# A change to a kernel

A Trainium2 kernel in raw Bass. Each change is traced through the code before it is run; then its result is given, and at the end why.

## The inputs

From the reference program:

~~~python
D_MODEL = 1024
BATCH = 1
SEQ = 256
DEPTH = 2
N_HEADS = 8
HEAD_DIM = D_MODEL // N_HEADS
ROT_DIM = HEAD_DIM // 4
ROPE_THETA = 500000.0
D_FF = ((8 * D_MODEL // 3 + 255) // 256) * 256
MOBA_BLOCK = 256
MOBA_TOPK = 3
MOBA_Q_CHUNK = 64
SB_Q_BLOCK = 128
N_A_LAYERS = DEPTH // 2
N_B_LAYERS = DEPTH - N_A_LAYERS
DEEPNORM_ALPHA = (2.0 * DEPTH) ** 0.25
DEEPNORM_BETA = (8.0 * DEPTH) ** -0.25
LN_EPS = 1e-5
N_SUB = 3
NEG_INF = -1e30
kernel_name = 'yoco_moba_stickbreak_macaron_deepnorm_adaln'
_drawn_inputs = setup_inputs
def setup_inputs(seed: int = 0) -> dict:
    key = jax.random.key(seed)
    ks = jax.random.split(key, 14)
    d, f = D_MODEL, D_FF
    nrm = jax.random.normal
    return {
        'x': nrm(ks[0], (BATCH, SEQ, d), jnp.float32),
        'c': nrm(ks[1], (BATCH, d), jnp.float32),
        'w_ada': nrm(ks[2], (DEPTH, d, 3 * N_SUB * d), jnp.float32) * (0.1 * d ** -0.5),
        'b_ada': nrm(ks[3], (DEPTH, 3 * N_SUB * d), jnp.float32) * 0.01,
        'ln_g': 1.0 + 0.02 * nrm(ks[4], (DEPTH, N_SUB, d), jnp.float32),
        'ln_b': 0.02 * nrm(ks[5], (DEPTH, N_SUB, d), jnp.float32),
        'w_ffn_in': nrm(ks[6], (DEPTH, 2, d, 2 * f), jnp.float32) * d ** -0.5,
        'w_ffn_out': nrm(ks[7], (DEPTH, 2, f, d), jnp.float32) * (f ** -0.5 * DEEPNORM_BETA),
        'w_qkv_a': nrm(ks[8], (N_A_LAYERS, d, 3 * d), jnp.float32) * d ** -0.5,
        'w_q_b': nrm(ks[9], (N_B_LAYERS, d, d), jnp.float32) * d ** -0.5,
        'w_kv_ada': nrm(ks[10], (d, 2 * d), jnp.float32) * (0.1 * d ** -0.5),
        'b_kv_ada': nrm(ks[11], (2 * d,), jnp.float32) * 0.01,
        'w_kv_b': nrm(ks[12], (d, 2 * d), jnp.float32) * d ** -0.5,
        'w_o': nrm(ks[13], (DEPTH, d, d), jnp.float32) * (d ** -0.5 * DEEPNORM_BETA),
    }
def setup_inputs(seed=0):
    import zlib
    import numpy as np
    out = dict(_drawn_inputs(seed))
    spreads = {}
    factors = {'b_ada': 8.0, 'b_kv_ada': 8.0}
    for name, (base, spread) in spreads.items():
        noise = np.random.default_rng([zlib.crc32(name.encode()), seed]).standard_normal(out[name].shape)
        drawn = base * np.exp(spread * noise) if base else spread * noise
        out[name] = __import__('jax').numpy.asarray(drawn.astype(out[name].dtype))
    for name, factor in factors.items():
        out[name] = (out[name] * factor).astype(out[name].dtype)
    return out
~~~

## The kernel

This version passes the check below. Parts that the changes do not touch are left out, as marked.

~~~python
import math
from contextlib import ExitStack
import numpy as np
import concourse.bass as bass
from concourse import mybir
F32 = mybir.dt.float32
F32R = mybir.dt.float32r
BF16 = mybir.dt.bfloat16
ACT = mybir.ActivationFunctionType
ALU = mybir.AluOpType
AX = mybir.AxisListType
P = 128
D = 1024
SEQ = 256
KT = D // P
TT = SEQ // P
HEADS = 8
DH = D // HEADS
ROT = DH // 4
# ... lines 20 to 26 left out
CH = 2048
RAW = 6
STAGED = 8
# ... lines 30 to 47 left out
UNITS = len(ORDER)
# ... lines 49 to 57 left out
        (unit(1, 6), unit(1, 7), 4)]
GATE_OF = [unit(0, 2), unit(0, 5), unit(0, 8), unit(1, 2), unit(1, 5), unit(1, 8)]
# ... lines 60 to 65 stand in the diff
    0, 128, 256, 384, 512, 640, 896, 1152)
C_ALL = 1280
# ... lines 68 to 71 left out
def build(nc, x, c, w_ada, b_ada, ln_g, ln_b, w_ffn_in, w_ffn_out, w_qkv_a, w_q_b,
          w_kv_ada, b_kv_ada, w_kv_b, w_o, consts, out):
    ctx = ExitStack()
    with ctx:
        def sb(name, shape, dt=F32):
            return ctx.enter_context(nc.sbuf_tensor(name, shape, dt))
        def sem(name):
            return ctx.enter_context(nc.semaphore(name))
        raw = sb("raw", [P, RAW, CH])
# ... lines 81 to 85 left out
        x_sb = sb("x_sb", [P, TT, D])
        hT_hi = sb("hT_hi", [P, KT, SEQ], F32R)
        hT_lo = sb("hT_lo", [P, KT, SEQ], F32R)
# ... lines 89 to 94 left out
        b_row = sb("b_row", [P, D])
# ... lines 96 to 99 left out
        modT = sb("modT", [P, UNITS, KT])
# ... lines 101 to 106 left out
        sd = sb("sd", [P, TT])
        rstd = sb("rstd", [P, TT])
# ... lines 109 to 125 left out
        cos_t = cst[0:ROT, C_COS:C_COS + SEQ]
        sin_t = cst[0:ROT, C_SIN:C_SIN + SEQ]
# ... lines 128 to 134 left out
        z = qT[:, :, :].rearrange("p (t h) s -> p t (h s)", t=TT)
        h_fulls = [h_full[:, :, :], tmp[:, 0:1024].rearrange("p (k t) -> p k t", k=KT)]
        psum = ctx.enter_context(nc.psum_tensor("psum", [P, 8, 512], F32))
        gu = [psum[:, 0, :], psum[:, 1, :]]
        misc = [psum[:, 2, :], psum[:, 3, :]]
        misc2 = psum[:, 2:4, :].rearrange("p b n -> p (b n)")
# ... lines 141 to 156 stand in the diff
        c_in = sem("c_in")
        rows_in = sem("rows_in")
# ... lines 159 to 162 left out
        ln_row_in = sem("ln_row_in")
        turned = sem("turned")
        h_act = sem("h_act")
        h_dve = sem("h_dve")
        h_hi_ready = sem("h_hi_ready")
        h_lo_ready = sem("h_lo_ready")
# ... lines 169 to 179 left out
        sd_ready = sem("sd_ready")
        xn_ready = sem("xn_ready")
        x_ready = sem("x_ready")
        out_done = sem("out_done")
# ... lines 184 to 197 left out
        expn_done = sem("expn_done")
        ln1p_done = sem("ln1p_done")
# ... lines 200 to 205 stand in the diff
        def ada_view(w):
            return w.rearrange("(p k) n -> p k n", k=8)
        def columns_chunk(w, start):
            return [rows_by_tile(w)[:, half * 4:half * 4 + 4, bass.ds(start, 256)] for half in range(2)]
        def inner_chunk(w, start):
            return [rows_by_tile(w)[:, :, bass.ds(start + half * DFF, P)] for half in range(2)]
        def rows_chunk(w, start):
            return [rows_by_tile(w[bass.ds(start + half * P, P), :]) for half in range(2)]
        def staged(m):
            if m < RAW:
                return raw[:, m, :].rearrange("p (k n) -> p k n", k=2), raw_in[m]
            return ada[:, m % 2, :, :], staged_in[m % 2]
# ... lines 218 to 221 left out
        def _(sp):
            def load(n, halves, at=None):
                if at is not None or n >= RAW:
                    sp.wait_ge(w_lo_ready, n - RAW + 1 if at is None else at + (n - RAW + 1))
                else:
                    sp.wait_ge(acc_steps, 2 * n + 2)
                for half, src in enumerate(halves):
                    dst = raw[:, n % RAW, half * (CH // 2):(half + 1) * (CH // 2)]
                    sp.dma_start(dst.rearrange("p (k n) -> p k n", n=src.shape[2]), src).then_inc(raw_in[n % RAW], 16)
            def load_step(w_in, w_out, n, s, b=None):
                at, c = (None, 0) if b is None else (6 * b, 512 * b)
# ... lines 233 to 235 left out
            def load_ffn(f):
# ... lines 237 to 242 left out
                if f == 0:
                    sp.dma_start(cst[:, P:], consts[:, P:]).then_inc(cst_in, 16)
                with sp.Fori(0, (STEPS - 1 - peeled) // 2) as b:
# ... lines 246 to 249 left out
                for j in range(4):
                    load(N_WO[layer] + j, rows_chunk(w_o[layer], 256 * j))
# ... lines 252 to 259 stand in the diff
                sp.dma_start(x_sb[:, t, :], x[0, t * P:(t + 1) * P, :]).then_inc(x_in, 16)
            load_ffn(0)
# ... lines 262 to 268 left out
            for n, w, at in PROJ[2]:
                load(n, columns_chunk(w, at))
# ... lines 271 to 279 stand in the diff
                layer, j = ORDER[u]
                w, b = (w_kv_ada, b_kv_ada) if layer == KV else (w_ada[layer], b_ada[layer])
                if u in GATE_OF:
                    g = GATE_OF.index(u)
                    if g:
                        pool.wait_ge(acc_steps, 8 * GATE_OF[g - 1] + 1)
                    else:
                        pool.wait_ge(set_up, 1)
                    pool.dma_start(bias0[0:1, :], b[j * D:(j + 1) * D].rearrange("(a n) -> a n", a=1))\
                        .then_inc(bias_in, 16)
                for q in range(4):
                    pool.wait_ge(acc_steps, 8 * u + 2 * q - 2)
                    pool.dma_start(ada[:, q % 2, :, :],
                                   ada_view(w)[:, 2 * q:2 * q + 2, j * D:(j + 1) * D])\
                        .then_inc(ada_in[q % 2], 16)
            for u in range(STAGED // 4, UNITS):
                load_unit(u)
        @block.scalar
        def _(act):
            def split_hi(n, at=0, turn=0):
                act.wait_ge(raw_in[n % RAW], 32 * (n // RAW + 1) + 16 + 32 * turn)
                if n >= SPL:
                    act.wait_ge(w_used, n + at - SPL + 1)
                nc.scalar.activation(w_hi[:, n % SPL, :], raw[:, n % RAW, :], ACT.Copy).then_inc(w_hi_ready, 1)
            def silu(f, n, s, t, at=0):
                act.wait_ge(w_used, (n + 3 * s - 1 if s else n) + t + 1 + at)
                nc.scalar.activation(silu_t[:, t, :], gu[t][:, 0:SEQ], ACT.Silu).then_inc(silu_ready, 1)
            def inner_hi(f, s, t, turn=0):
                act.wait_ge(a_ready, 2 * STEPS * f + 2 * s + t + 1 + 4 * turn)
                nc.scalar.activation(a_hi[:, s % 2, t, :], a_full[:, t, :], ACT.Copy).then_inc(a_hi_ready, 1)
            def ffn_step(f, n, s, at=0, turn=0):
                for t in range(2):
                    silu(f, n, s, t, at)
                    split_hi(n + 3 * s + 2 + t, at, turn)
                    inner_hi(f, s, t, turn)
                split_hi(n + 3 * s + 4, at, turn)
            def ffn(f):
# ... lines 317 to 319 left out
                with act.Fori(0, LOOPS) as b:
                    for s in (1, 2):
                        ffn_step(f, n, s, at=6 * b, turn=b)
                    if first_unit is not None:
                        keep_unit(b + first_unit)
# ... lines 325 to 328 left out
                split_hi(n + 3 * s + 2)
                inner_hi(f, s, 0)
                silu(f, n, s, 1)
                inner_hi(f, s, 1)
                if f < 3:
# ... lines 334 to 342 stand in the diff
                last.then_inc(mod_ready, 1)
            def load_ln_rows(i):
                if i:
                    act.wait_ge(x_ready, 2 * i)
                act.dma_start(g_row[:, :], ln_g[i // 3, i % 3, :].partition_broadcast(P)).then_inc(ln_row_in, 16)
                act.dma_start(b_row[:, :], ln_b[i // 3, i % 3, :].partition_broadcast(P)).then_inc(ln_row_in, 16)
            def keep_gate(i):
# ... lines 350 to 368 stand in the diff
                nc.scalar.activation(y_tok[t], z[:, t, :], ACT.Square, bias=nmean[:, t:t + 1],
                                     accum_out=sq[:, t:t + 1]).then_inc(sq_ready, 1)
                act.wait_ge(sq_ready, 2 * i + t + 1)
                nc.scalar.activation(sd[:, t:t + 1], sq[:, t:t + 1], ACT.Sqrt, scale=1.0 / D, bias=eps_t[:, 0:1])\
                  .then_inc(sd_ready, 1)
            def norm(i, h, last_chunk):
                deviation(i, 0)
# ... lines 376 to 383 stand in the diff
                nc.scalar.activation(hT_hi[:, h, :], gu[h % 2][:, 0:SEQ], ACT.Copy).then_inc(yT_hi_ready, 1)
            nc.scalar.preload_act_table(ACT.Silu)
# ... lines 386 to 392 left out
            act.wait_ge(c_in, 16)
# ... lines 394 to 406 stand in the diff
            n = N_QKV
            for i in range(8):
                split_hi(n + i + 2)
# ... lines 410 to 412 left out
                if i == 0:
                    act.wait_ge(x_ready, 2)
                nc.scalar.activation((qT, kT)[i // 4][:, 2 * (i % 4):2 * (i % 4) + 2, :],
                                     gu[i % 2].rearrange("p (h t) -> p h t", h=2), ACT.Copy).then_inc(proj_kept, 1)
            nc.scalar.preload_act_table(ACT.Exp)
            def keep_v(i):
                act.wait_ge(w_used, n + 8 + i + 1)
                nc.scalar.activation(v_sb[:, :, 256 * i:256 * i + 256],
                                     gu[i % 2].rearrange("p (t n) -> p t n", t=2), ACT.Copy).then_inc(proj_kept, 1)
            def soft_exp(h):
                act.wait_ge(nmax_ready, h + 1)
                if h >= 2:
                    act.wait_ge(probT_ready, h - 1)
                nc.scalar.activation(prob[:, h % 2, 0:P], y[h % 2][:, 0:P], ACT.Exp, scale=SCALE,
                                     bias=nmx[:, h, 0:1], accum_out=rs[:, h, 0:1])
                nc.scalar.activation(prob[:, h % 2, P:384], y[h % 2][:, P:384], ACT.Exp, scale=SCALE,
                                     bias=nmx[:, h, 1:2], accum_out=rs[:, h, 1:2]).then_inc(exp_done, 1)
            def keep_probT(h):
                act.wait_ge(probT_ready, h + 1)
                nc.scalar.activation(qT[:, h, :], y[2 + h % 2][:, 0:SEQ], ACT.Copy)
# ... lines 433 to 440 stand in the diff
            for h in range(4):
                keep_yT(0, h)
            keep_gate(1)
            split_hi(N_WO[0] + 2)
            keep_yT(0, 4)
            keep_yT(0, 5)
            split_hi(N_WO[0] + 3)
# ... lines 448 to 450 left out
            split_hi(N_WO[0] + 4)
# ... lines 452 to 454 left out
            norm(2, 3, LAST_CHUNK[2])
# ... lines 456 to 464 stand in the diff
                    h_hi(4, 1)
                act.wait_ge(w_used, n + i + 1)
                if i < 4:
                    nc.scalar.activation(kT[:, 2 * i:2 * i + 2, :], gu[i % 2].rearrange("p (h t) -> p h t", h=2),
                                         ACT.Copy).then_inc(proj_kept, 1)
                else:
                    nc.scalar.activation(v_sb[:, :, 256 * (i - 4):256 * (i - 4) + 256],
                                         gu[i % 2].rearrange("p (t n) -> p t n", t=2), ACT.Copy)\
# ... lines 473 to 478 left out
            def stick_logs(h):
                act.wait_ge(z_ready, h + 1)
                if h >= 4:
                    act.wait_ge(pv_ready, HEADS + h - 3)
# ... lines 483 to 490 left out
            for i in range(4):
# ... lines 492 to 496 left out
                if i == 0:
                    act.wait_ge(x_ready, 2 * 3 + 2)
                nc.scalar.activation(qT[:, 2 * i:2 * i + 2, :], gu[i % 2].rearrange("p (h t) -> p h t", h=2),
                                     ACT.Copy, scale=SCALE).then_inc(proj_kept, 1)
# ... lines 501 to 511 left out
            for j in range(1, 3):
                split_hi(N_WO[1] + j + 2)
# ... lines 514 to 520 left out
        def _(dve):
            steps = [0]
            def own(instruction):
                steps[0] += 1
                instruction.then_inc(dve_step, 1)
                dve.wait_ge(dve_step, steps[0])
            def split_lo(n, at=0):
                dve.wait_ge(w_hi_ready, n + at + 1)
                nc.vector.tensor_tensor(w_lo[:, n % SPL, :], raw[:, n % RAW, :], w_hi[:, n % SPL, :].bitcast(F32),
                                        ALU.subtract).then_inc(w_lo_ready, 1)
            def accumulate(u, q, gate_i=None):
                sums = acc[:, :]
                if isinstance(u, int) and u < STAGED // 4:
                    src, landed = staged(4 * u + q)
                    dve.wait_ge(landed, 16)
                    if u == 0:
                        sums = acc0
                else:
                    src = ada[:, q % 2, :, :]
                    dve.wait_ge(ada_in[q % 2], 32 * u + (16 * (q // 2) + 16 - 8 * STAGED))
# ... lines 541 to 546 stand in the diff
                            nc.vector.tensor_scalar(sums, src[:, r, :], factor, None, ALU.mult).then_inc(acc_steps, 1)
                            continue
                        dve.wait_ge(bias_in, 16 * gate_i + 16)
                        base = bias0[:, :]
                    else:
                        dve.wait_ge(acc_steps, 8 * u + 2 * q + r)
                        base = sums
                    nc.vector.scalar_tensor_tensor(out=sums, in0=src[:, r, :], scalar=factor, in1=base,
                                                   op0=ALU.mult, op1=ALU.add).then_inc(acc_steps, 1)
            def coefficients(i):
                shift, scale, norm_i = H_OF[i]
                dve.wait_ge(mod_ready, kept(scale))
                a, b = coef[:, i, 0, :], coef[:, i, 1, :]
                both = modT[:, shift:scale + 1, :]
                own(nc.vector.tensor_tensor(both, both, biasT[:, BIAS_AT[shift]:BIAS_AT[scale] + 1, :], ALU.add))
                if norm_i is None:
                    nc.vector.tensor_copy(b, modT[:, shift, :])
                    nc.vector.tensor_scalar_add(a, modT[:, scale, :], 1.0).then_inc(coef_ready, 1)
# ... lines 565 to 570 left out
                nc.vector.scalar_tensor_tensor(out=a, in0=modT[:, scale, :], scalar=1.0, in1=g_t,
                                               op0=ALU.add, op1=ALU.mult).then_inc(coef_ready, 1)
            def inner(f, s, t, turn=0):
                dve.wait_ge(silu_ready, 2 * STEPS * f + 2 * s + t + 1 + 4 * turn)
                nc.vector.tensor_tensor(a_full[:, t, :], gu[t][:, SEQ:2 * SEQ], silu_t[:, t, :], ALU.mult)\
                  .then_inc(a_ready, 1)
            def inner_lo(f, s, t, turn=0):
                dve.wait_ge(a_hi_ready, 2 * STEPS * f + 2 * s + t + 1 + 4 * turn)
                nc.vector.tensor_tensor(a_lo[:, s % 2, t, :], a_full[:, t, :], a_hi[:, s % 2, t, :].bitcast(F32),
                                        ALU.subtract).then_inc(a_lo_ready, 1)
# ... lines 581 to 590 left out
            def ffn(f, operands):
                n, i, first_unit = N_FFN[f], NORM_OF_FFN[f], FIRST_UNIT[f]
                ffn_step(f, n, 0)
                with dve.Fori(0, LOOPS) as b:
                    if first_unit is None:
                        for s in (1, 2):
                            ffn_step(f, n, s, at=6 * b, turn=b)
                    else:
                        u = b + first_unit
                        ffn_step(f, n, 1, at=6 * b, turn=b, u=u, parts=((0,), (1,), ()))
                        ffn_step(f, n, 2, at=6 * b, turn=b, u=u, parts=((2,), (3,), ()))
                ffn_step(f, n, STEPS - 2, u=GATE_OF[i], parts=((0, 1), (2,), (3,)), gate_i=i)
# ... lines 603 to 607 left out
                    coefficients(h)
                inner(f, s, 1)
# ... lines 610 to 629 stand in the diff
                own(nc.vector.scalar_tensor_tensor(out=z[:, t, cols], in0=x_sb[:, t, cols], scalar=ALPHA,
                                                   in1=z[:, t, cols], op0=ALU.mult, op1=ALU.add,
                                                   accum_out=total[:, part:part + 1]))
            def residual_first(i):
                dve.wait_ge(gate_ready, i + 1)
                dve.wait_ge(y_ready, 2 * i + 1)
                residual(0, 0, D, 0)
                nc.vector.tensor_scalar(nmean[:, 0:1], total[:, 0:1], -1.0 / D, None, ALU.mult).then_inc(mean_ready, 1)
                dve.wait_ge(y_ready, 2 * i + 2)
                residual(1, 0, D // 2, 1)
            def residual_second(i):
                dve.wait_ge(w_used, LAST_CHUNK[i] + 1)
                residual(1, D // 2, D // 2, 2)
                nc.vector.tensor_scalar(nmean[:, 1:2], total[:, 1:2], total[:, 2:3], -1.0 / D, ALU.add, ALU.mult)\
                  .then_inc(mean_ready, 1)
            def normalise(i, t):
                dve.wait_ge(sd_ready, 2 * i + t + 1)
                own(nc.vector.reciprocal(rstd[:, t:t + 1], sd[:, t:t + 1]))
                for half in range(2):
                    part = z[:, t, half * (D // 2):(half + 1) * (D // 2)]
                    nc.vector.tensor_scalar(part, part, nmean[:, t:t + 1], rstd[:, t:t + 1],
                                            ALU.add, ALU.mult).then_inc(xn_ready, 1)
            def new_x(i, t):
                dve.wait_ge(ln_row_in, 32 * (i + 1))
                dve.wait_ge(xn_ready, 4 * i + 2 * t + 2)
                own(nc.vector.tensor_tensor(x_sb[:, t, :], z[:, t, :], g_row[:, :], ALU.mult))
                nc.vector.tensor_tensor(x_sb[:, t, :], x_sb[:, t, :], b_row[:, :], ALU.add).then_inc(x_ready, 1)
            def norm(i, h, last_chunk):
                residual_first(i)
                normalise(i, 0)
                residual_second(i)
# ... lines 661 to 688 stand in the diff
            nc.vector.memset(bias0[:, :], 0.0).then_inc(set_up, 1)
            dve.wait_ge(cond_ready, 1)
# ... lines 691 to 703 stand in the diff
            n = N_QKV
            def rope(i):
                side = (qT, kT)[i // 4][0:ROT, 2 * (i % 4):2 * (i % 4) + 2, :]
                two = [ROT, 2, SEQ]
# ... lines 708 to 710 left out
                own(nc.vector.tensor_tensor(rope_t.rearrange("p (h t) -> p h t", h=2),
                                            misc[i % 2][0:ROT, :].rearrange("p (h t) -> p h t", h=2),
                                            sin_t.unsqueeze(1).to_broadcast(two), ALU.mult))
                own(nc.vector.tensor_tensor(side, side, cos_t.unsqueeze(1).to_broadcast(two), ALU.mult))
                nc.vector.tensor_tensor(side, side, rope_t.rearrange("p (h t) -> p h t", h=2), ALU.add)\
                  .then_inc(rope_done, 1)
            for i in range(8):
# ... lines 718 to 720 left out
                if i == 0:
                    dve.wait_ge(cst_in, 32)
                    for m, mask in enumerate((ident, causal, strict)):
                        last = nc.vector.tensor_copy(masks[:, m, :], mask)
                    last.then_inc(masks_ready, 1)
                if 2 <= i < 6:
                    accumulate(GATE_OF[1], i - 2, 1)
            def soft_max(h):
                dve.wait_ge(score_ready, h + 1)
                nc.vector.reduce_max(mx[:, h, 0:1], y[h % 2][:, 0:P], AX.X)
                own(nc.vector.reduce_max(mx[:, h, 1:2], y[h % 2][:, P:384], AX.X))
                nc.vector.tensor_scalar(nmx[:, h, :], mx[:, h, :], -SCALE, None, ALU.mult).then_inc(nmax_ready, 1)
            def soft_scale(h):
                dve.wait_ge(exp_done, h + 1)
                own(nc.vector.reciprocal(rinv[:, h, :], rs[:, h, :]))
                nc.vector.tensor_scalar(prob[:, h % 2, 0:P], prob[:, h % 2, 0:P], rinv[:, h, 0:1], None, ALU.mult)
                nc.vector.tensor_scalar(prob[:, h % 2, P:384], prob[:, h % 2, P:384], rinv[:, h, 1:2], None,
                                        ALU.mult).then_inc(prob_ready, 1)
            for i in range(4):
                soft_max(2 * i)
                soft_max(2 * i + 1)
# ... lines 742 to 749 stand in the diff
            split_lo(N_WO[0] + 2)
            keep_yT(0, 4)
# ... lines 752 to 758 left out
            norm(2, 3, LAST_CHUNK[2])
            for i in range(8):
# ... lines 761 to 774 stand in the diff
                if h >= 2:
                    dve.wait_ge(stick_ready, h - 1)
                own(nc.vector.scalar_tensor_tensor(out=sp_t[:, h % 2, :], in0=y[h % 4][:, 0:384], scalar=0.0,
                                                   in1=stick[:, h % 4, :], op0=ALU.max, op1=ALU.add))
                nc.vector.tensor_tensor(sp_t[:, h % 2, 0:P], sp_t[:, h % 2, 0:P], keep, ALU.mult)
                nc.vector.tensor_tensor(sp_t[:, h % 2, SEQ:384], sp_t[:, h % 2, SEQ:384], keep, ALU.mult)\
                  .then_inc(keepsum_ready, 1)
# ... lines 782 to 789 stand in the diff
                    split_lo(N_WO[1] + 2)
            for j in range(1, 3):
# ... lines 792 to 796 left out
        def _(pe):
            def three(dst, stat, mov, start, stop):
                (s_hi, s_lo), (m_hi, m_lo) = stat, mov
                nc.tensor.matmul(dst, s_hi, m_hi, start=start, stop=False)
                nc.tensor.matmul(dst, s_hi, m_lo, start=False, stop=False)
                return nc.tensor.matmul(dst, s_lo, m_hi, start=False, stop=stop)
# ... lines 803 to 808 left out
            def w_rows(n, j, half):
                at = j * 1024 + half * 512
                return w_hi[:, n % SPL, at:at + 512], w_lo[:, n % SPL, at:at + 512]
            def h_all(k):
# ... lines 813 to 823 stand in the diff
            def turn_unit(u, sums=acc):
                pe.wait_ge(acc_steps, 8 * u + 8)
                for k in range(KT):
                    last = nc.tensor.transpose(misc[k // 4][:, (k % 4) * P:(k % 4 + 1) * P],
                                               sums[:, k * P:(k + 1) * P], ident)
                last.then_inc(unit_out, 1)
            def spread_gate(i):
                pe.wait_ge(acc_steps, 8 * GATE_OF[i] + 8)
                for half in range(2):
                    last = nc.tensor.matmul(misc[half], neg_ones[:, :], acc[:, half * 512:(half + 1) * 512],
                                            start=True, stop=True)
                last.then_inc(unit_out, 1)
            def columns_out(n, dst, inner=False, at=0, h=None):
# ... lines 837 to 844 stand in the diff
            def tokens_out(n, dst, signal_first=False):
                pe.wait_ge(w_lo_ready, n + 1)
                for t in range(TT):
                    for k in range(KT):
                        last = three(dst[:, t * 256:(t + 1) * 256], h_tok(k, t), w_wide(n, k),
                                     k == 0, k == KT - 1)
                    if t == 0 and signal_first:
                        last.then_inc(kv_tile_done, 1)
                last.then_inc(w_used, 1)
            def clear(bank):
                nc.tensor.matmul(bank, zeros[:, 0:P], zeros[:, :], start=True, stop=False)
            def stay_busy(times):
                for _ in range(times):
                    nc.tensor.matmul(gu[0], zeros[:, 0:P], zeros[:, :], start=True, stop=True)
            def first_pair(n, h, src, ready, inner=False):
                if src is not None:
                    for t in range(TT):
                        turn_tile(src, t, ready(t))
                        stay_busy(WAIT_PRODUCTS[t])
# ... lines 864 to 867 left out
            def add_rows(n, operand, t, first=False, last=False, halves=(0, 1)):
                for j in range(2):
                    hi, lo = operand(j, t)
                    for half in halves:
                        m = w_rows(n, j, half)
                        dst = y[2 * t + half]
# ... lines 874 to 890 left out
            def in_tile(f, n, s, t, at=0, turn=0):
                pe.wait_ge(a_ready, 2 * STEPS * f + 2 * s + t - 1 + 4 * turn)
# ... lines 893 to 897 left out
            def ffn_out(f, n, s, at=0, turn=0):
                pe.wait_ge(*inner_done(f, s, turn))
# ... lines 900 to 902 left out
            def ffn(f, src, ready):
# ... lines 904 to 919 left out
                pe.wait_ge(mod_ready, kept(GATE_OF[NORM_OF_FFN[f]]))
# ... lines 921 to 925 left out
            def weigh_values(layer, h, first, second):
                if layer == 0:
                    pe.wait_ge(probT_kept, h + 1)
                if h >= 2:
                    pe.wait_ge(yT_lo_ready, HEADS * layer + h - 1)
# ... lines 931 to 935 left out
            def output_rows(layer, j):
                pe.wait_ge(yT_lo_ready, HEADS * layer + 2 * j + 2)
# ... lines 938 to 940 left out
            def output_end(layer):
                last_pair(N_WO[layer] + 2, (heads_pair(2), heads_pair(3)),
                          ((yT_lo_ready, HEADS * layer + 6), (yT_lo_ready, HEADS * layer + 8)))
# ... lines 944 to 946 left out
            for r in range(2):
                last = nc.tensor.transpose(misc[1][:, 48 * r:48 * r + 48], tmp[0:48, r * P:(r + 1) * P],
                                           ident[0:48, 0:48])
            for block_ in range(2):
                last = nc.tensor.transpose(misc[1][:, 96 + 80 * block_:176 + 80 * block_],
                                           tmp[0:80, (2 + block_) * P:(3 + block_) * P], ident[0:80, 0:80])
# ... lines 953 to 965 stand in the diff
                if i >= 2:
                    pe.wait_ge(rope_done, i - 1)
                nc.tensor.matmul(misc[i % 2], rot_m,
# ... lines 969 to 977 left out
            def scores(h):
# ... lines 979 to 985 left out
                nc.tensor.matmul(s[:, SEQ:384], ident_b, causal_b, start=False, stop=True).then_inc(score_ready, 1)
            def turn_probs(h):
# ... lines 988 to 990 left out
                for b in range(3):
                    last = nc.tensor.transpose(y[2 + h % 2][:, b * P:(b + 1) * P], prob[:, h % 2, b * P:(b + 1) * P],
                                               ident)
                last.then_inc(probT_ready, 1)
# ... lines 995 to 1009 left out
            spread_gate(1)
# ... lines 1011 to 1014 left out
            output_end(0)
# ... lines 1016 to 1022 stand in the diff
                pe.wait_ge(proj_kept, 12 + i - 1)
# ... lines 1024 to 1030 left out
            def stick_scores(h):
                s = y[h % 4]
                nc.tensor.matmul(s[:, 0:SEQ], kT[:, h, 0:P], qT[:, h, :], start=True, stop=True)
                nc.tensor.matmul(s[:, SEQ:384], kT[:, h, P:SEQ], qT[:, h, P:SEQ], start=False, stop=True,
                                 skip_group_check=True).then_inc(z_ready, 1)
            def stick_log_weights(h):
                pe.wait_ge(keepsum_ready, h + 1)
                s, first, second = y[h % 4], sp_t[:, h % 2, 0:SEQ], sp_t[:, h % 2, SEQ:384]
                for dst, stat, mov in ((s[:, 0:SEQ], tri, first), (s[:, P:SEQ], neg_ones[:, :], second),
                                       (s[:, SEQ:384], tri, second), (s[:, 0:P], ident_b, strict_b),
                                       (s[:, SEQ:384], ident_b, strict_b)):
                    last = nc.tensor.matmul(dst, stat, mov, start=False, stop=True, skip_group_check=True)
                last.then_inc(stick_ready, 1)
            for h in range(HEADS + 3):
# ... lines 1045 to 1050 left out
                if h < HEADS:
                    pe.wait_ge(proj_kept, 21 + h // 2)
# ... lines 1053 to 1062 stand in the diff
            ffn(3, z, normed(4))
_INS = ["x", "c", "w_ada", "b_ada", "ln_g", "ln_b", "w_ffn_in", "w_ffn_out", "w_qkv_a", "w_q_b",
        "w_kv_ada", "b_kv_ada", "w_kv_b", "w_o"]
def shape_constants():
# ... lines 1067 to 1073 left out
    half = ROT // 2
    freq = np.power(np.float32(500000.0), -np.arange(half, dtype=np.float32) * np.float32(2.0) / np.float32(ROT))
    angle = np.arange(SEQ, dtype=np.float32)[None, :] * freq.astype(np.float32)[:, None]
    for i in range(2):
        a[i * half:(i + 1) * half, C_COS:C_COS + SEQ] = np.cos(angle)
        a[i * half:(i + 1) * half, C_SIN:C_SIN + SEQ] = np.sin(angle)
    for i in range(half):
        a[i + half, C_ROT + i] = -1.0
# ... lines 1082 to 1098 left out
~~~

## The check

Each version is built for the chip and then run in the instruction-level simulator with its race detector on. The run must end, and the outputs must be finite and agree with the reference within bounds. A version can fail by a data race, a semaphore race, a deadlock, NaN or inf, wrong values, a read of memory that it has not written, or a refusal by the build. The simulator fills memory that was never written with NaN and refuses most reads of bytes that still belong to an earlier tile.

## Change 1, to the kernel above

~~~diff
--- before.py
+++ after.py
@@ -60,6 +60,7 @@
 def kept(u):
     return sum(v not in GATE_OF for v in range(u + 1))
 FIRST_UNIT = [unit(0, 3), unit(KV, 0), unit(1, 3), None]
+START_PRODUCTS = (10, 20)
 WAIT_PRODUCTS = (13, 9)
 GATE_W = [0.5, 1.0, 0.5, 0.5, 1.0, 0.5]
 C_ID, C_TRI, C_CAUSAL, C_STRICT, C_KEEP, C_COS, C_SIN, C_ROT = (
@@ -141,16 +142,18 @@
         y = [psum[:, 4 + i, :] for i in range(4)]
         y_tok = [psum[:, 4 + 2 * t:6 + 2 * t, :].rearrange("p b n -> p (b n)") for t in range(TT)]
         tr_bank = [misc, y[0:2]]
+        start_bank = [y[2:4], y[0:2]]
         raw_in = [sem(f"raw_in{i}") for i in range(RAW)]
         w_hi_ready = sem("w_hi_ready")
         w_lo_ready = sem("w_lo_ready")
         w_used = sem("w_used")
         ada_in = [sem(f"ada_in{i}") for i in range(2)]
-        staged_in = [sem(f"staged_in{i}") for i in range(2)]
+        staged_in = [sem(f"staged_in{i}") for i in range(3)]
         bias_in = sem("bias_in")
         acc_steps = sem("acc_steps")
         unit_out = sem("unit_out")
         mod_ready = sem("mod_ready")
+        second_half_kept = sem("second_half_kept")
         masks_ready = sem("masks_ready")
         cst_in = sem("cst_in")
         x_in = sem("x_in")
@@ -200,6 +203,8 @@
         keepsum_ready = sem("keepsum_ready")
         stick_ready = sem("stick_ready")
         weight_ready = sem("weight_ready")
+        def bank_of(i):
+            return start_bank if i == 0 else tr_bank
         block = ctx.enter_context(nc.Block())
         def rows_by_tile(w):
             return w.rearrange("(k p) n -> p k n", p=P)
@@ -252,8 +257,12 @@
             sp.dma_start(cond[:, :], c.rearrange("a (p k) -> p (a k)", k=8)).then_inc(c_in, 16)
             for m in range(STAGED):
                 dst, landed = staged(m)
-                sp.dma_start(dst, ada_view(w_ada[0])[:, 2 * (m % 4):2 * (m % 4) + 2,
-                                                     1024 * (m // 4):1024 * (m // 4 + 1)]).then_inc(landed, 16)
+                src = ada_view(w_ada[0])[:, 2 * (m % 4):2 * (m % 4) + 2, D * (m // 4):D * (m // 4 + 1)]
+                if m < STAGED - 1:
+                    sp.dma_start(dst, src).then_inc(landed, 16)
+                else:
+                    sp.dma_start(dst[:, 0, :], src[:, 0, :]).then_inc(landed, 16)
+                    sp.dma_start(dst[:, 1, :], src[:, 1, :]).then_inc(staged_in[2], 16)
                 if m == 3:
                     sp.dma_start(cst[:, 0:P], consts[:, 0:P]).then_inc(cst_in, 16)
             for t in range(TT):
@@ -271,9 +280,11 @@
             load_wo(1)
             load_ffn(3)
             for t in range(TT):
-                sp.wait_ge(x_ready, 2 * 5 + t + 1)
-                sp.dma_start(out[0, t * P:(t + 1) * P, :], x_sb[:, t, :]).then_inc(out_done, 16)
-            sp.wait_ge(out_done, 32)
+                for half in range(2):
+                    sp.wait_ge(x_ready, 2 * 5 + 2 * t + half + 1)
+                    cols = slice(half * (D // 2), (half + 1) * (D // 2))
+                    sp.dma_start(out[0, t * P:(t + 1) * P, cols], x_sb[:, t, cols]).then_inc(out_done, 16)
+            sp.wait_ge(out_done, 64)
         @block.gpsimd
         def _(pool):
             def load_unit(u):
@@ -334,9 +345,9 @@
                     split_hi(n + 3 * s + 3)
                 nc.scalar.preload_act_table(ACT.Sqrt)
                 keep_gate(NORM_OF_FFN[f])
-            def keep_unit(u):
+            def keep_unit(u, tiles=KT):
                 act.wait_ge(unit_out, u + 1)
-                for k in range(KT):
+                for k in range(tiles):
                     src = misc[k // 4][:, (k % 4) * P:(k % 4 + 1) * P]
                     last = nc.scalar.activation(src, src, ACT.Copy,
                                                 accum_out=modT[:, bass.ds(u, 1), k:k + 1].rearrange("p a k -> p (a k)"))
@@ -350,19 +361,34 @@
                 act.wait_ge(unit_out, GATE_OF[i] + 1)
                 nc.scalar.activation(gate[:, :], misc2, ACT.Copy, scale=-GATE_W[i], bias=GATE_W[i])\
                   .then_inc(gate_ready, 1)
-            def h_modulate(i, t):
+            def h_modulate(i, t, hi_too=False):
                 act.wait_ge(turned, 4 * i + 2 * t + 1)
                 act.wait_ge(coef_ready, i + 1)
                 for k in range(KT // 2):
-                    last = nc.scalar.activation(h_fulls[t][:, k, :], tr_bank[t][0][:, k * P:(k + 1) * P], ACT.Identity,
+                    last = nc.scalar.activation(h_fulls[t][:, k, :], bank_of(i)[t][0][:, k * P:(k + 1) * P], ACT.Identity,
                                                 scale=coef[:, i, 0, k:k + 1], bias=coef[:, i, 1, k:k + 1])
-                last.then_inc(h_act, 1)
+                    if t == 1 and k % 2 == 1:
+                        last.then_inc(h_act, 1)
+                        if hi_too:
+                            h_hi_pair(i, k // 2)
+                if t == 0:
+                    last.then_inc(h_act, 1)
+                elif hi_too:
+                    for pair in (2, 3):
+                        h_hi_pair(i, pair)
             def h_hi(i, t):
-                act.wait_ge(h_act, 2 * i + t + 1)
-                nc.scalar.activation(hT_hi[:, 0:4, t * P:(t + 1) * P], h_fulls[t][:, 0:4, :], ACT.Copy)\
-                  .then_inc(h_hi_ready, 1)
-                act.wait_ge(h_dve, 2 * i + t + 1)
-                nc.scalar.activation(hT_hi[:, 4:8, t * P:(t + 1) * P], h_fulls[t][:, 4:8, :], ACT.Copy)\
+                if t == 1:
+                    for pair in range(4):
+                        h_hi_pair(i, pair)
+                    return
+                act.wait_ge(h_act, 3 * i + 1)
+                nc.scalar.activation(hT_hi[:, 0:4, 0:P], h_fulls[0][:, 0:4, :], ACT.Copy).then_inc(h_hi_ready, 1)
+                act.wait_ge(h_dve, 3 * i + 1)
+                nc.scalar.activation(hT_hi[:, 4:8, 0:P], h_fulls[0][:, 4:8, :], ACT.Copy).then_inc(h_hi_ready, 1)
+            def h_hi_pair(i, pair):
+                act.wait_ge(h_act if pair < 2 else h_dve, 3 * i + 2 + pair % 2)
+                k = 2 * pair
+                nc.scalar.activation(hT_hi[:, k:k + 2, P:SEQ], h_fulls[1][:, k:k + 2, :], ACT.Copy)\
                   .then_inc(h_hi_ready, 1)
             def deviation(i, t):
                 act.wait_ge(mean_ready, 2 * i + t + 1)
@@ -376,8 +402,7 @@
                 h_modulate(h, 0)
                 deviation(i, 1)
                 h_hi(h, 0)
-                h_modulate(h, 1)
-                h_hi(h, 1)
+                h_modulate(h, 1, hi_too=True)
                 split_hi(last_chunk + 2)
             def keep_yT(layer, h):
                 act.wait_ge(pv_ready, HEADS * layer + h + 1)
@@ -394,13 +419,12 @@
             nc.scalar.activation(cond[:, :], cond[:, :], ACT.Silu).then_inc(cond_ready, 1)
             act.wait_ge(rows_turned, 1)
             nc.scalar.activation(rowsT[:, :], misc[1][:, 0:256], ACT.Copy).then_inc(rows_ready, 1)
-            keep_unit(0)
-            keep_unit(1)
-            split_hi(0)
+            keep_unit(0, KT // 2)
+            keep_unit(1, KT // 2)
             h_modulate(0, 0)
             h_hi(0, 0)
-            h_modulate(0, 1)
-            h_hi(0, 1)
+            split_hi(0)
+            h_modulate(0, 1, hi_too=True)
             split_hi(1)
             ffn(0)
             norm(0, 1, LAST_CHUNK[0])
@@ -433,8 +457,8 @@
                 nc.scalar.activation(kT[:, h, 0:P], y[2 + h % 2][:, SEQ:384], ACT.Copy).then_inc(probT_kept, 1)
             for i in range(4):
                 soft_exp(2 * i)
+                soft_exp(2 * i + 1)
                 split_hi(n + 8 + i + 2)
-                soft_exp(2 * i + 1)
                 keep_v(i)
                 keep_probT(2 * i)
                 keep_probT(2 * i + 1)
@@ -456,9 +480,10 @@
             n = N_KV
             for i in range(8):
                 split_hi(n + i + 2)
-                if i == 7:
+                if i == 5:
                     h_modulate(4, 0)
                     h_modulate(4, 1)
+                if i == 7:
                     act.wait_ge(kv_tile_done, 1)
                     h_hi(4, 0)
                     act.wait_ge(w_used, n + 8)
@@ -541,6 +566,8 @@
                     if q == 0:
                         dve.wait_ge(unit_out, u)
                 for r in range(2):
+                    if isinstance(u, int) and 4 * u + q == STAGED - 1 and r == 1:
+                        dve.wait_ge(staged_in[2], 16)
                     factor = cond[:, 2 * q + r:2 * q + r + 1]
                     if q == 0 and r == 0:
                         if gate_i is None:
@@ -610,20 +637,37 @@
                 inner_lo(f, s, 1)
                 if f < 3:
                     split_lo(n + 3 * s + 3)
-            def h_modulate(i, t):
+            def h_modulate(i, t, lo_too=False):
                 dve.wait_ge(turned, 4 * i + 2 * t + 2)
                 dve.wait_ge(coef_ready, i + 1)
                 for k in range(KT // 2, KT):
-                    last = nc.vector.tensor_scalar(h_fulls[t][:, k, :], tr_bank[t][1][:, (k - 4) * P:(k - 3) * P],
+                    last = nc.vector.tensor_scalar(h_fulls[t][:, k, :], bank_of(i)[t][1][:, (k - 4) * P:(k - 3) * P],
                                                    coef[:, i, 0, k:k + 1], coef[:, i, 1, k:k + 1], ALU.mult, ALU.add)
-                last.then_inc(h_dve, 1)
+                    if t == 1 and k % 2 == 1:
+                        last.then_inc(h_dve, 1)
+                        if lo_too:
+                            h_lo_pair(i, k // 2 - 2)
+                if t == 0:
+                    last.then_inc(h_dve, 1)
+                elif lo_too:
+                    for pair in (2, 3):
+                        h_lo_pair(i, pair)
             def h_lo(i, t):
+                if t == 1:
+                    for pair in range(4):
+                        h_lo_pair(i, pair)
+                    return
                 for half in range(2):
-                    dve.wait_ge(h_hi_ready, 4 * i + 2 * t + half + 1)
-                    nc.vector.tensor_tensor(hT_lo[:, 4 * half:4 * half + 4, t * P:(t + 1) * P],
-                                            h_fulls[t][:, 4 * half:4 * half + 4, :],
-                                            hT_hi[:, 4 * half:4 * half + 4, t * P:(t + 1) * P].bitcast(F32),
+                    dve.wait_ge(h_hi_ready, 6 * i + half + 1)
+                    nc.vector.tensor_tensor(hT_lo[:, 4 * half:4 * half + 4, 0:P],
+                                            h_fulls[0][:, 4 * half:4 * half + 4, :],
+                                            hT_hi[:, 4 * half:4 * half + 4, 0:P].bitcast(F32),
                                             ALU.subtract).then_inc(h_lo_ready, 1)
+            def h_lo_pair(i, pair):
+                dve.wait_ge(h_hi_ready, 6 * i + 2 + pair + 1)
+                k = 2 * pair
+                nc.vector.tensor_tensor(hT_lo[:, k:k + 2, P:SEQ], h_fulls[1][:, k:k + 2, :],
+                                        hT_hi[:, k:k + 2, P:SEQ].bitcast(F32), ALU.subtract).then_inc(h_lo_ready, 1)
             def residual(t, c0, width, part):
                 cols = slice(c0, c0 + width)
                 own(nc.vector.tensor_tensor(z[:, t, cols], y_tok[t][:, cols], gate[:, cols], ALU.mult))
@@ -661,28 +705,38 @@
                 h_modulate(h, 0)
                 normalise(i, 1)
                 h_lo(h, 0)
-                h_modulate(h, 1)
-                h_lo(h, 1)
+                h_modulate(h, 1, lo_too=True)
                 new_x(i, 0)
                 split_lo(last_chunk + 2)
                 new_x(i, 1)
             def last_norm(i):
-                def scaled(t):
-                    dve.wait_ge(sd_ready, 2 * i + t + 1)
-                    own(nc.vector.reciprocal(rstd[:, t:t + 1], sd[:, t:t + 1]))
+                def centred(t):
                     own(nc.vector.scalar_tensor_tensor(out=z[:, t, :], in0=z[:, t, :], scalar=nmean[:, t:t + 1],
                                                        in1=g_row[:, :], op0=ALU.add, op1=ALU.mult))
-                    nc.vector.scalar_tensor_tensor(out=x_sb[:, t, :], in0=z[:, t, :], scalar=rstd[:, t:t + 1],
-                                                   in1=b_row[:, :], op0=ALU.mult, op1=ALU.add).then_inc(x_ready, 1)
+                def scaled(t):
+                    own(nc.vector.reciprocal(rstd[:, t:t + 1], sd[:, t:t + 1]))
+                    for half in range(2):
+                        cols = slice(half * (D // 2), (half + 1) * (D // 2))
+                        nc.vector.scalar_tensor_tensor(out=x_sb[:, t, cols], in0=z[:, t, cols], scalar=rstd[:, t:t + 1],
+                                                       in1=b_row[:, cols], op0=ALU.mult, op1=ALU.add)\
+                          .then_inc(x_ready, 1)
                 residual_first(i)
+                dve.wait_ge(ln_row_in, 32 * (i + 1))
+                dve.wait_ge(sd_ready, 2 * i + 1)
+                centred(0)
                 residual_second(i)
-                dve.wait_ge(ln_row_in, 32 * (i + 1))
                 scaled(0)
+                dve.wait_ge(sd_ready, 2 * i + 2)
+                centred(1)
                 scaled(1)
             def keep_yT(layer, h):
                 dve.wait_ge(yT_hi_ready, HEADS * layer + h + 1)
                 nc.vector.tensor_tensor(hT_lo[:, h, :], gu[h % 2][:, 0:SEQ], hT_hi[:, h, :].bitcast(F32),
                                         ALU.subtract).then_inc(yT_lo_ready, 1)
+            def keep_second_half(u):
+                dve.wait_ge(unit_out, u + 1)
+                nc.vector.reduce_sum(modT[:, u, KT // 2:KT], misc[1].rearrange("p (k n) -> p k n", n=P), AX.X)\
+                  .then_inc(second_half_kept, 1)
             nc.vector.memset(eps_t[:, :], EPS)
             nc.vector.memset(neg_ones[:, :], -1.0)
             nc.vector.memset(zeros[:, :], 0.0)
@@ -691,13 +745,16 @@
             for u in range(2):
                 for q in range(4):
                     accumulate(u, q)
+                    if u == 1 and q == 0:
+                        keep_second_half(0)
+            keep_second_half(1)
             dve.wait_ge(rows_ready, 1)
+            dve.wait_ge(second_half_kept, 2)
             coefficients(0)
-            for t in range(TT):
-                h_modulate(0, t)
+            h_modulate(0, 0)
+            h_lo(0, 0)
             split_lo(0)
-            for t in range(TT):
-                h_lo(0, t)
+            h_modulate(0, 1, lo_too=True)
             split_lo(1)
             ffn(0, (1,))
             norm(0, 1, LAST_CHUNK[0])
@@ -742,8 +799,8 @@
                 if i == 0:
                     rope(7)
                 soft_scale(2 * i)
+                soft_scale(2 * i + 1)
                 split_lo(n + 8 + i + 2)
-                soft_scale(2 * i + 1)
             coefficients(2)
             for h in range(4):
                 keep_yT(0, h)
@@ -761,14 +818,17 @@
                 split_lo(N_KV + i + 2)
                 if i == 2:
                     coefficients(4)
-            for t in range(TT):
-                h_modulate(4, t)
+                if i == 5:
+                    for t in range(TT):
+                        h_modulate(4, t)
             for t in range(TT):
                 h_lo(4, t)
             ffn(2, (5,))
             norm(3, 5, LAST_CHUNK[3])
             for i in range(4):
                 split_lo(N_Q + i + 2)
+                if i < 3:
+                    accumulate(GATE_OF[4], i, 4)
             coefficients(6)
             def stick_sums(h):
                 dve.wait_ge(ln1p_done, h + 1)
@@ -782,8 +842,8 @@
             for h in range(HEADS + 3):
                 if h < HEADS:
                     stick_sums(h)
-                    if h % 2 == 1:
-                        accumulate(GATE_OF[4], h // 2, 4)
+                if h == 1:
+                    accumulate(GATE_OF[4], 3, 4)
                 if h >= 3:
                     keep_yT(1, h - 3)
                 if h == 4:
@@ -813,11 +873,11 @@
                 return hT_hi[:, k, :], hT_lo[:, k, :]
             def h_tok(k, t):
                 return hT_hi[:, k, t * P:(t + 1) * P], hT_lo[:, k, t * P:(t + 1) * P]
-            def turn_tile(src, t, ready=None):
+            def turn_tile(src, t, ready=None, banks=tr_bank):
                 for k in range(KT):
                     if ready and k % 4 == 0:
                         pe.wait_ge(ready[0], ready[1] + k // 4)
-                    last = nc.tensor.transpose(tr_bank[t][k // 4][:, (k % 4) * P:(k % 4 + 1) * P],
+                    last = nc.tensor.transpose(banks[t][k // 4][:, (k % 4) * P:(k % 4 + 1) * P],
                                                src[:, t, k * P:(k + 1) * P], ident)
                     if k % 4 == 3:
                         last.then_inc(turned, 1)
@@ -837,8 +897,8 @@
                 pe.wait_ge(w_lo_ready, n + at + 1)
                 for j in range(2):
                     for k in range(KT):
-                        if h is not None and j == 0 and k % 4 == 0:
-                            pe.wait_ge(h_lo_ready, 4 * h + 3 + k // 4)
+                        if h is not None and j == 0 and k % 2 == 0:
+                            pe.wait_ge(h_lo_ready, 6 * h + 3 + k // 2)
                         last = three(dst[:, j * SEQ:(j + 1) * SEQ], w_cols(n, k, j, inner), h_all(k),
                                      k == 0, k == KT - 1)
                 last.then_inc(w_used, 1)
@@ -953,13 +1013,14 @@
             last.then_inc(rows_turned, 1)
             pe.wait_ge(rows_ready, 1)
             turn_unit(0, acc0)
+            pe.wait_ge(x_in, 16 * TT)
+            turn_tile(x_sb, 0, banks=start_bank)
+            turn_tile(x_sb, 1, banks=start_bank)
+            stay_busy(START_PRODUCTS[0])
             pe.wait_ge(mod_ready, 1)
+            pe.wait_ge(second_half_kept, 1)
             turn_unit(1)
-            pe.wait_ge(mod_ready, 2)
-            pe.wait_ge(x_in, 16 * TT)
-            turn_tile(x_sb, 0)
-            turn_tile(x_sb, 1)
-            stay_busy(10)
+            stay_busy(START_PRODUCTS[1])
             ffn(0, None, None)
             def rotate(i):
                 pe.wait_ge(proj_kept, i + 1)
@@ -1016,7 +1077,7 @@
             ffn(1, z, normed(1))
             first_pair(N_KV, 3, z, normed(2))
             for i in range(2, 8):
-                if i == 7:
+                if i == 4:
                     pe.wait_ge(x_ready, 2 * 2 + 2)
                     turn_tile(x_sb, 0)
                     turn_tile(x_sb, 1)
@@ -1053,10 +1114,11 @@
                     stick_scores(h)
                 if 2 <= h <= HEADS + 1:
                     stick_log_weights(h - 2)
+                if h == HEADS:
+                    spread_gate(4)
                 if h >= 3:
                     pe.wait_ge(weight_ready, h - 2)
                     weigh_values(1, h - 3, stick[:, (h - 3) % 4, 0:SEQ], stick[:, (h - 3) % 4, SEQ:384])
-            spread_gate(4)
             for j in range(2):
                 output_rows(1, j)
             output_end(1)
~~~

### Trace

1. Hunks in order.
- Constants: `START_PRODUCTS`; `start_bank` (tile 0 to `y[2:4]`, tile 1 to `y[0:2]`); a third `staged_in`; `second_half_kept`; `bank_of`.
- SP: staged load 7 split in two; output in four halves, `out_done` 64.
- ACT: `keep_unit(u, tiles)`; `h_modulate`, `h_hi` and `h_hi_pair` count `h_act`, `h_hi_ready` anew; start reordered; `soft_exp` pair before `split_hi`; `h_modulate(4, ·)` at i == 5.
- DVE: wait on `staged_in[2]`; `h_lo` pairs; `last_norm` reordered, with two `x_ready` increments per tile; `keep_second_half`; start, soft-scale and KV reordered; gate 4's accumulation moved earlier.
- PE: `turn_tile` bank argument; `columns_out` thresholds; start reordered; `x_sb` turned at i == 4; `spread_gate(4)` at h == 8.

2. Split staged load. m = 7 goes to `ada[:, 1]`. Row 0 raises `staged_in[1]` to 16 and row 1 raises `staged_in[2]` to 16, so two flying DMAs share no semaphore. `accumulate(1, 3)` waits for `landed` at 16 before r = 0 and for `staged_in[2]` before r = 1. Could Pool overwrite row 1 too soon? For u = 2, q = 1 it waits for `acc_steps` 8·2+2−2 = 16, the last product of unit 1. Both rows have been read by then.

3. New counts. Per index i, `h_act` rises once for t = 0 and at k = 1, 3 for t = 1: three. `h_dve` rises once, then at k = 5, 7: three. ACT pairs 0, 1 wait for `h_act` 3i+2, 3i+3; pairs 2, 3 wait for the same numbers on `h_dve`. `h_hi_ready` rises 2+4 = 6. DVE waits for 6i+1, 6i+2, then 6i+3+pair. `h_lo_ready` also rises by 6. `columns_out` waits for 6h+3+k//2: k = 0 gives pair 0 and k = 6 gives 6h+6, pair 3. For h = 4 the numbers are 27 to 30, and 30 is the total after five indices. Every printed threshold agrees.

4. Can the interleaved pairs lock? ACT does k = 0, 1, pair 0, k = 2, 3, pair 1, none of which need DVE's tile 1 work. DVE does k = 4, 5, raises `h_dve`, then waits for pair 0. ACT pair 2 needs 3i+2, already raised; pair 3 needs 3i+3, raised after DVE's pair 0, which needs only ACT's pair 0. No cycle. `h_lo_pair` reads ACT-written `h_fulls[1]` columns behind ACT's `h_hi_ready`; pairs 2, 3 are DVE's own output, passed through ACT's wait on `h_dve`.

5. Start on ACT and DVE. ACT: keep 0, keep 1, modulate 0, hi 0, `split_hi(0)`, modulate 1, `split_hi(1)`. DVE: coefficients, modulate 0, lo 0, `split_lo(0)`, modulate 1, `split_lo(1)`. Apart from the pairs inside modulate 1, which step 4 covers, each wait of one list on the other points to an earlier item, so they advance together.

6. Who writes the second half of modT? `keep_unit(u, KT // 2)` writes k = 0..3 from `misc[0]`; `keep_second_half` reduces `misc[1]`, viewed [P, 4, 128], into `modT[:, u, 4:8]`. Both form the same sums. ACT and DVE use different banks, so there is no PSUM collision. DVE waits for `second_half_kept` 2 before `coefficients(0)`, covering its own writes, and `mod_ready` covers ACT's.

7. Does PE overwrite misc under a reader? Before `turn_unit(1)` it waits for `mod_ready` 1 and `second_half_kept` 1, covering both banks. The removed `mod_ready` 2 wait guarded tile 0 in misc, which now goes to `y[2:4]`. The next misc write lies in `ffn(0)`; its first product waits for `h_lo_ready` 3, which follows `coefficients(0)` and therefore both keepers of unit 1. The order is transitive. The x DMAs have no wait, so PE's early wait for `x_in` 32 cannot hang it.

8. Does `keep_second_half(0)` after `accumulate(1, 0)` hang? It needs `unit_out` 1, from PE after eight `acc_steps` and `rows_ready`. Neither needs later DVE work. `turn_unit(1)` needs 16 steps, which DVE reaches after `mod_ready`-independent work.

9. Start banks against `ffn(0)`. ACT reads y[2], y[0]; DVE reads y[3], y[1]; PE's dummy products write `gu[0]`. A complete `columns_out` waits for `h_lo_ready` 6, after all four reads. Where `clear` is called for y[2] and y[3] is left out. Tile 1 already occupied y[0:2], so a shared clear after the first product is covered; nothing printed places one earlier.

10. Soft-max reorder. `soft_exp(2i+1)` needs `nmax_ready` 2i+2, raised before any soft scale of that trip, and `probT_ready` 2i from earlier turns. `soft_scale(2i+1)` needs `exp_done` 2i+2, now reached before ACT's split. The delayed split is chunk n+10+i, while trip i multiplies n+8+i. At i = 0, chunks n+8 and n+9 were already split in the projection loop. No cycle appears in the printed waits.

11. KV move. At i == 4 PE waits for `x_ready` 6, raised by `new_x(2, 1)` before DVE's KV loop. It turns tiles into misc and y[0:2], last read by modulation 3, which precedes `h_lo_ready` 24. ACT and DVE at i == 5 need `turned` 17 to 20. PE's entry to i = 4 uses chunks split by i = 2 and keeps by i = 3, all earlier. `coefficients(4)` ran at i = 2. hT itself is still protected by `kv_tile_done` and `w_used` n+8. `h_full` and tmp receive data two trips earlier; their index 3 readers are complete.

12. Gate 4. `accumulate` q = 0 needs `unit_out` GATE_OF[4]. Gate 3 was spread in `ffn(2)`, and DVE passed its `gate_ready` 4 in `norm(3, ...)`, so acc is free. Consecutive unit order rests partly on the omitted `ORDER`. q = 0, 1, 2 run at i = 0, 1, 2 and q = 3 at h = 1, preserving step order. Pool's loads depend only on those steps. `spread_gate(4)` at h = 8 waits for eight steps, passed at h = 1. Printed stick work uses y and gu; misc is free after modulation 5. The omitted ACT lines place `keep_gate(4)`.

13. Last norm. `centred(0)` rewrites `z[:, 0, :]` only after `sd_ready` 11, which follows ACT's Square through `sq_ready`. It does not touch `z[:, 1]`. It now waits for `ln_row_in` 192 before `residual_second`. Should ACT issue these row loads only after `deviation(5, 1)`, there would be a cycle; the calling line is left out, and `load_ln_rows(5)` itself needs only `x_ready` 10. (z + nmean)·g, then ·rstd + b, is the old formula. `x_ready` reaches 11 to 14, matching SP's 11, 12, 13, 14; four DMAs give 64. Each half was written before its increment.

14. Operand rules. All new DVE operations take at most one PSUM tensor, and outputs are fp32 or the existing F32R tile. Row slices of `b_row` match the z slices, and all start at partition 0.

15. Weighing. No fault follows from the printed lines. The riskiest new access is the x transpose into y[2:4] before `ffn(0)`, closed for products by `pe.wait_ge(h_lo_ready, 6 * h + 3 + k // 2)`. The remaining doubt lies in the unseen clear and row-load call sites, where a race or deadlock could sit. The forecast is a pass.

Verdict before the run: it passes the check (chance of passing: 88 in 100).

### Result

The version passed the check.

## Why change 1 passed

A near version failed with a semaphore race:

~~~text
SemaphoreRace: DVE (I-2047) waits for semaphore $100 raw_in0 >= 16, which can be met by SP (I-53) (incremented it to 16) and also by SP (I-54) (incremented it to 32): on hardware the wait may pass after either.
~~~

From that version to this one:

~~~diff
--- before.py
+++ after.py
@@ -149,5 +149,5 @@
         w_used = sem("w_used")
         ada_in = [sem(f"ada_in{i}") for i in range(2)]
-        staged_in = [sem(f"staged_in{i}") for i in range(2)]
+        staged_in = [sem(f"staged_in{i}") for i in range(3)]
         bias_in = sem("bias_in")
         acc_steps = sem("acc_steps")
@@ -258,7 +258,10 @@
             for m in range(STAGED):
                 dst, landed = staged(m)
-                for r in range(2):
-                    sp.dma_start(dst[:, r, :], ada_view(w_ada[0])[:, 2 * (m % 4) + r, D * (m // 4):D * (m // 4 + 1)])\
-                      .then_inc(landed, 16)
+                src = ada_view(w_ada[0])[:, 2 * (m % 4):2 * (m % 4) + 2, D * (m // 4):D * (m // 4 + 1)]
+                if m < STAGED - 1:
+                    sp.dma_start(dst, src).then_inc(landed, 16)
+                else:
+                    sp.dma_start(dst[:, 0, :], src[:, 0, :]).then_inc(landed, 16)
+                    sp.dma_start(dst[:, 1, :], src[:, 1, :]).then_inc(staged_in[2], 16)
                 if m == 3:
                     sp.dma_start(cst[:, 0:P], consts[:, 0:P]).then_inc(cst_in, 16)
@@ -306,5 +309,5 @@
         def _(act):
             def split_hi(n, at=0, turn=0):
-                act.wait_ge(raw_in[n % RAW], 32 * (n // RAW + 2) + 32 * turn)
+                act.wait_ge(raw_in[n % RAW], 32 * (n // RAW + 1) + 16 + 32 * turn)
                 if n >= SPL:
                     act.wait_ge(w_used, n + at - SPL + 1)
@@ -555,4 +558,5 @@
                 if isinstance(u, int) and u < STAGED // 4:
                     src, landed = staged(4 * u + q)
+                    dve.wait_ge(landed, 16)
                     if u == 0:
                         sums = acc0
@@ -563,6 +567,6 @@
                         dve.wait_ge(unit_out, u)
                 for r in range(2):
-                    if isinstance(u, int) and u < STAGED // 4:
-                        dve.wait_ge(landed, 16 * (r + 1))
+                    if isinstance(u, int) and 4 * u + q == STAGED - 1 and r == 1:
+                        dve.wait_ge(staged_in[2], 16)
                     factor = cond[:, 2 * q + r:2 * q + r + 1]
                     if q == 0 and r == 0:
~~~

The change splits one staged load, chunk 7, into two DMAs, and this is where it could most easily have broken. The near version split every staged load and raised one `landed` twice, while DVE waited `dve.wait_ge(landed, 16 * (r + 1))`. Its message names `raw_in0 >= 16`, which either I-53 or I-54 can meet. Neither row's DMA was ordered before the other, so 16 did not prove that row 0 had landed. The Trainium skill's DMA page gives the rule: with two DMAs in flight on one semaphore, their partial engine completions can fill the count.

Here chunks 0 to 6 are one DMA each. Chunk 7 raises `landed` for row 0 and `staged_in[2]` for row 1, and `dve.wait_ge(staged_in[2], 16)` stands before r = 1, so each wait has a single source. The first weight load on each `raw_in` (n < RAW) starts only behind `sp.wait_ge(acc_steps, 2 * n + 2)`, after both rows of the chunk have been used; the loads after it wait for `w_lo_ready`. `split_hi` accordingly counts 16 + 32 = 48 on the first pass. The near version needed 64, its `32 * (n // RAW + 2)`.

The trace in hindsight. The forecast was right. Step 2 decided the risk that the near version exposes: row 0 and row 1 of chunk 7 raise different semaphores, and Pool's refill waits for 16 steps. It did not spell out the `raw_in` side, where `acc_steps` holds back the first weight load of each slot. Recounted, the pair thresholds are 27 to 30 for h = 4, `turned` is 17 to 20, and `x_ready` is 11 to 14. Steps 9, 12 and 13 rested partly on left-out lines: the clear of y[2] and y[3], `ORDER` and the `keep_gate(4)` place, and the call of `load_ln_rows(5)`. The pass settles that the checker found no race or deadlock there; the chip itself was not run.

To carry over. When one DMA is split so that its parts can be consumed separately, check that each partial wait has its own semaphore, or that the second DMA's increment is ordered after the first DMA's full increment or after the first wait. Then recount every later threshold on the old semaphore.
